# A change to a kernel

A Trainium2 kernel in raw Bass. Each change is traced through the code before it is run; then its result is given, and at the end why.

## The inputs

From the reference program:

~~~python
D_MODEL = 1024
BATCH = 1
SEQ = 512
DEPTH = 2
HEAD_DIM = 64
GM_GROUPS = 4
GM_CHUNK = 128
GM_WIDTH = GM_GROUPS * HEAD_DIM
DA_HEADS = 4
DA_QK_DIM = HEAD_DIM // 2
DA_V_DIM = HEAD_DIM
DA_QK_WIDTH = DA_HEADS * 2 * DA_QK_DIM
DA_WIDTH = DA_HEADS * DA_V_DIM
NSA_HEADS = 8
NSA_KV_GROUPS = 2
NSA_WIDTH = NSA_HEADS * HEAD_DIM
NSA_KV_WIDTH = NSA_KV_GROUPS * HEAD_DIM
CMP_LEN = 32
CMP_STRIDE = 16
CMP_HIDDEN = 256
SLC_LEN = 64
SLC_TOPK = 16
WIN = 512
FORCE_BONUS = 1000.0
Q_BLOCK = 128
SLC_Q_BLOCK = 64
D_FF = 2816
ROPE_THETA = 10000.0
EPS = 1e-6
N_MOD = 9
D_MIX = GM_WIDTH + DA_WIDTH + NSA_WIDTH
IN_WIDTHS = (GM_WIDTH, GM_WIDTH,
             DA_QK_WIDTH, DA_QK_WIDTH, DA_WIDTH,
             NSA_WIDTH, NSA_KV_WIDTH, NSA_KV_WIDTH, NSA_KV_WIDTH,
             NSA_KV_WIDTH, NSA_KV_WIDTH, NSA_KV_WIDTH, 3 * NSA_HEADS)
D_IN = 2 * GM_WIDTH + 2 * DA_QK_WIDTH + DA_WIDTH + NSA_WIDTH + 6 * NSA_KV_WIDTH + 3 * NSA_HEADS
DEPTH_2 = 1
D_MIX_2 = D_MODEL
def setup_inputs(seed=0):
    out = dict(first_inputs(seed))
    for name, value in second_inputs(seed + 1).items():
        if name != "x":
            out[name + "_2"] = value
    return out
def setup_inputs(seed=0):
    import zlib
    import numpy as np
    out = dict(_drawn_inputs(seed))
    spreads = {}
    factors = {'gm_ln_g': 5.217, 'da_lambda': 8.0, 'da_sub_g': 4.984, 'nsa_cmp_pe': 28.253}
    for name, (base, spread) in spreads.items():
        noise = np.random.default_rng([zlib.crc32(name.encode()), seed]).standard_normal(out[name].shape)
        drawn = base * np.exp(spread * noise) if base else spread * noise
        out[name] = __import__('jax').numpy.asarray(drawn.astype(out[name].dtype))
    for name, factor in factors.items():
        out[name] = (out[name] * factor).astype(out[name].dtype)
    return out
~~~

## The kernel

This version passes the check below. Parts that the changes do not touch are left out, as marked.

~~~python
import math
from contextlib import ExitStack
import numpy as np
import concourse.bass as bass
from concourse import mybir
F32 = mybir.dt.float32
U32 = mybir.dt.uint32
F32R = mybir.dt.float32r
BF16 = mybir.dt.bfloat16
ALU = mybir.AluOpType
ACT = mybir.ActivationFunctionType
X = mybir.AxisListType.X
P = 128
D = 1024
S = 512
L = 2
KD = D // P
TT = S // P
# ... lines 19 to 21 left out
NC = (S - 32) // 16 + 1
# ... lines 23 to 27 left out
TOP = 16
# ... lines 29 to 38 left out
TG, TD, TVS, TVW, TGT, NTOK = 0, 256, 512, 640, 768, 792
# ... lines 40 to 58 left out
def semaphores(nc, ctx, names, stage):
    sems = {}
    for n in names.split():
        n, _, many = n.partition("*")
        own = [ctx.enter_context(nc.semaphore(f"{stage}_{n}{k}" if many else f"{stage}_{n}")) for k in range(int(many or 1))]
        sems[n] = own if many else own[0]
    return sems
def zero(sp, sems):
    for own in sems.values():
        for s in own if isinstance(own, list) else [own]:
            sp.sem_clear(s)
class Handover:
    def __init__(self):
        self.before, self.now = None, None
    def take(self, nc, stage, names):
        ctx = ExitStack()
        self.now = (ctx, semaphores(nc, ctx, names, stage))
        return self.now[1]
# ... lines 77 to 82 left out
        self.before = self.now
# ... lines 84 to 96 left out
def first_modulation(nc, T):
    ROWS = 8
    with ExitStack() as ctx:
        M = T.sems.take(nc, "first", "lc_c lc_silu lc_const lc_x*2 lc_par m_row*8 m_dot m_ch m_pre n_sq n_sum n_root n_rstd "
                                "w_in*4 w_hi w_lo")
# ... lines 102 to 177 left out
S_SEMS = "w_in*2 w_hi w_lo w_mm "
Q_SEMS = "n_sq n_acc n_sum n_root n_rstd "
class Stream:
    def __init__(self, nc, T, M, first):
        self.nc, self.T, self.M, self.first = nc, T, M, first
    def ahead(self, sp=None, act=None, pool=None, pe=None):
        if sp is not None:
            for j in range(2):
                sp.sem_inc(self.M["w_in"][j], 32)
        if act is not None:
            act.sem_inc(self.M["w_hi"], 3)
        if pool is not None:
            pool.sem_inc(self.M["w_lo"], 5)
        if pe is not None:
            pe.sem_inc(self.M["w_mm"], 4)
    def load(self, sp, i, j):
        sp.wait_ge(self.M["w_lo"], i * 4 + j + 1)
        sp.dma_start(self.T.wraw[:, j % 2], self.T.d["wts"][self.first + i * 4 + j]).then_inc(self.M["w_in"][j % 2], 16)
    def landed(self, sp, n):
        sp.wait_ge(self.M["w_in"][n % 2], 16 * (n // 2) + 16)
    def round(self, act, i, j):
        act.wait_ge(self.M["w_in"][j % 2], i * 32 + 16 * (j // 2) + 16)
        act.wait_ge(self.M["w_mm"], i * 4 + j + 1)
        self.nc.scalar.activation(self.T.whi[:, j % 4], self.T.wraw[:, j % 2], ACT.Copy).then_inc(self.M["w_hi"], 1)
    def rest(self, pool, i, j):
        pool.wait_ge(self.M["w_hi"], i * 4 + j + 1)
        self.nc.gpsimd.tensor_tensor(self.T.wlo[:, j % 4], self.T.wraw[:, j % 2], self.T.whi[:, j % 4].bitcast(F32),
                                     ALU.subtract).then_inc(self.M["w_lo"], 1)
    def products(self, j, c, out, xh, xl, first, last):
        w = slice(c * P, (c + 1) * P)
        hi, lo = self.T.whi[:, j % 4, w], self.T.wlo[:, j % 4, w]
        self.nc.tensor.matmul(out, hi, xh, start=first, stop=False)
        self.nc.tensor.matmul(out, hi, xl, start=False, stop=False)
        return self.nc.tensor.matmul(out, lo, xh, start=False, stop=last)
# ... lines 212 to 219 left out
    def times(self, pe, i, j, out, xh, xl):
        self.slices(pe, i, j, out, [xh[:, k] for k in range(KD)], [xl[:, k] for k in range(KD)], 0, KD, True, True, None)
    def pair(self, pe, out, xh, xl, x_hi, x_lo, n=0, done=0, order=range(KD)):
        pe.wait_ge(self.M["w_lo"], n + 4)
        for at, k in enumerate(order):
# ... lines 225 to 235 left out
def keep_busy(nc, T, pe, out, n, width=S):
# ... lines 237 to 239 left out
HALVES = (slice(0, S // 2), slice(S // 2, S))
class Sums:
    def __init__(self, nc, T, M, acc, sq, ps):
        self.nc, self.T, self.M, self.acc, self.sq, self.ps = nc, T, M, acc, sq, ps
# ... lines 244 to 269 left out
    def rstd(self, dve):
# ... lines 271 to 274 left out
def token_sums(nc, T, out, x, first, last, tiles=range(TT)):
    for t in tiles:
        mm = nc.tensor.matmul(out[:, t:t + 1], x[:, t * P:(t + 1) * P], T.const[:, C_ONES:C_ONES + 1],
                              start=first and t == 0, stop=last and t == TT - 1, skip_group_check=True)
# ... lines 279 to 289 left out
        mm = nc.tensor.matmul(out[:, t * P:(t + 1) * P], T.wide[:, t * P:(t + 1) * P], T.const[:, C_IDENT:C_IDENT + P],
                              start=True, stop=True, skip_group_check=True)
    return mm
N_SEMS = "n_u n_hi n_lo "
def norm_split(nc, T, M, u, hi, lo, gain, shift, act=None, dve=None):
    slots = u.shape[1]
# ... lines 296 to 313 left out
        nc.vector.tensor_tensor(lo[:, k], x[:, k], hi[:, k].bitcast(F32), ALU.subtract).then_inc(M["x_lo"], 1)
FFN_T, PROJ_T, OUT_T = 2 * KF + 3 * KD, NZ, KD
FFN_SEMS = (N_SEMS + S_SEMS + Q_SEMS + "f_silu f_prod f_ahi f_act f_res f_par f_ch f_lam f_exp f_pre "
            "m_row*3 m_early*2 m_dot m_raw")
LAYER_T = 2 * FFN_T + PROJ_T + OUT_T
def ffn(nc, T, layer, which):
# ... lines 320 to 324 left out
    EARLY = 0 if which else 7
    ahead = which and layer + 1 < L
    col0, dots = (0, 16 * ahead) if which else (16 + 4 * EARLY, 56 - 4 * EARLY)
# ... lines 328 to 330 left out
    with ExitStack() as ctx:
        M = T.sems.take(nc, f"ffn{which}", FFN_SEMS)
# ... lines 333 to 342 left out
        c3.enter_context(nc.sbuf_tensor("f_hold" + T.tag + str(which), [P, 2 * (KF - KL), S], F32R))
# ... lines 344 to 347 left out
        with ExitStack() as c2:
            hh = c2.enter_context(nc.sbuf_tensor("f_hh" + T.tag + str(which), [P, KD, S], F32R))
            hl = c2.enter_context(nc.sbuf_tensor("f_hl" + T.tag + str(which), [P, KD, S], F32R))
# ... lines 351 to 354 left out
        W = Stream(nc, T, M, layer * LAYER_T + (FFN_T + PROJ_T + OUT_T if which else 0))
# ... lines 356 to 524 left out
def proj_mix(nc, T, layer):
    with ExitStack() as ctx:
        M = T.sems.take(nc, "proj_mix", N_SEMS + S_SEMS + "p_rope p_wt p_hi p_lo p_tmm p_tout z_act z_dve "
                                "r_w r_rot r_t1 r_rope r_ch r_var r_root r_tri r_vn r_gelu r_sq r_sg r_y r_sig "
                                "c_w1 c_pe c_zero c_mm1 c_silu c_turn c_hid c_mm2 c_k c_rot")
# ... lines 530 to 549 left out
        W = Stream(nc, T, M, layer * LAYER_T + FFN_T)
# ... lines 551 to 553 left out
        psG = ctx.enter_context(nc.psum_tensor("c_psG" + T.tag, [P, S], F32))
        psK = T.psN[:, :].rearrange("p (n c) -> p n c", n=4)
        hidden, turned = psG[:, 0:256], psG[:, 256:512].rearrange("p (a k n) -> p a k n", a=2, k=2)
# ... lines 557 to 566 left out
        with nc.Block() as block:
# ... lines 568 to 664 left out
            def _(pe):
# ... lines 666 to 674 left out
                def tokens(t):
                    for c, (c0, cn) in enumerate(chunks):
                        if t:
                            pe.wait_ge(M["p_tout"], 2 * (t - 1) + c + 1)
                        for k in range(KD):
                            if t == 0 and c == 0:
                                pe.wait_ge(M["p_lo"], k + 1)
                            xh, xl = hh[:, k, t * P:(t + 1) * P], hl[:, k, t * P:(t + 1) * P]
# ... lines 683 to 846 left out
def soft_attention(nc, T):
# ... lines 848 to 866 left out
    with ExitStack() as ctx:
        M = T.sems.take(nc, "soft_attention", "a_s a_nm a_e a_rc a_pr a_ch a_t a_te a_td a_pv a_o "
                                "a_cs a_cm a_ce a_cp a_ct a_cte a_gate b_sq b_sum b_mean b_root b_wide b_mm b_y")
# ... lines 870 to 881 left out
        rstd = sb("a_rstd", [P, 16])
# ... lines 883 to 893 left out
        with nc.Block() as block:
            @block.sync
            def _(sp):
                T.sems.zero_before(sp)
            @block.tensor
            def _(pe):
                def scores(g):
                    da, t, i, s = place(g)
                    n = P * (i + 1)
                    for h in range(2):
                        if g >= 2:
                            pe.wait_ge(M["a_e"], 2 * (g - 2) + h + 1)
                        if da:
                            p0, d = 64 * s + 32 * h, 32
                            lhs, rhs = T.z[p0:p0 + d, DQ + t, i * P:n], T.z[p0:p0 + d, DK + t, 0:n]
                        else:
                            p0, d = 64 * h, 64
                            lhs, rhs = T.z[p0:p0 + d, NQ + t, i * P:n], T.z[p0:p0 + d, (KS, KW)[s], 0:n]
                        nc.tensor.matmul(psS[:, g % 2, h, 0:n], lhs, rhs, start=True, stop=True,
                                         tile_position=(p0, 0))
                    for h in range(2):
                        mm = nc.tensor.matmul(psS[:, g % 2, h, i * P:n], T.maskb[:, 0:P], T.maskb[:, P:2 * P],
                                              start=False, stop=True, skip_group_check=True)
                        mm.then_inc(M["a_s"], 1)
# ... lines 918 to 968 left out
                def da_sums():
                    pe.wait_ge(M["b_sq"], DA_TILES)
                    for t in range(DA_TILES):
                        for i in range(TT):
                            at = SUM0 + 8 * t + 2 * i
# ... lines 974 to 1006 left out
            def _(act):
                def exps(g):
# ... lines 1009 to 1012 left out
                    for h in range(2):
                        act.wait_ge(M["a_nm"], 2 * g + h + 1)
                        at = 8 * t + 2 * i + s
# ... lines 1016 to 1019 left out
                def take_turned(g):
# ... lines 1021 to 1025 left out
                    nc.scalar.activation(PT[:, v % 2, s, 0, 0:i + 1, :].rearrange("p k q -> p (k q)"),
                                         psT[:, n % 2, 0:(i + 1) * P], ACT.Copy).then_inc(M["a_te"], 1)
# ... lines 1028 to 1045 left out
            def _(pool):
                def weigh(g):
# ... lines 1048 to 1050 left out
                    at = TGT + 3 * t + 1 + s
# ... lines 1052 to 1059 left out
            def _(dve):
# ... lines 1061 to 1074 left out
                def weights(g):
                    da, t, i, s = place(g)
                    q = g % SLOTS
                    dve.wait_ge(M["a_e"], 2 * g + 2)
                    if da:
                        n = P * (i + 1)
                        first = 8 * t + 2 * i + s
                        link(nc.vector.reciprocal(rc[:, q, 1:2], sm[:, q, 1:2]))
                        link(nc.vector.tensor_scalar(rc[:, q, 1:2], rc[:, q, 1:2], nlam[:, 0:1],
                                                     den[:, first:first + 1], ALU.mult, ALU.mult))
                        nc.vector.scalar_tensor_tensor(pb[:, q, 0, 0:n], pb[:, q, 1, 0:n], rc[:, q, 1:2],
                                                       pb[:, q, 0, 0:n], ALU.mult, ALU.add).then_inc(M["a_pr"], 1)
                    else:
                        nc.vector.reciprocal(rc[:, q], sm[:, q]).then_inc(M["a_rc"], 1)
# ... lines 1089 to 1096 left out
                def cmp_maxima(t):
# ... lines 1098 to 1107 left out
                    top = cst[:, 0].rearrange("p i r -> p (i r)").unsqueeze(2).to_broadcast([P, 2 * TT, NC])
                    nc.vector.tensor_tensor(csv, csv, top, ALU.subtract).then_inc(M["a_cm"], 1)
                def cmp_weigh(t):
# ... lines 1111 to 1113 left out
                    at = TGT + 3 * t
# ... lines 1115 to 1164 left out
        T.sems.leave()
def out_proj(nc, T, at):
    with ExitStack() as ctx:
        M = T.sems.take(nc, "out_proj", S_SEMS + Q_SEMS + "x_hi x_lo o_res o_pre")
# ... lines 1169 to 1173 left out
        W = Stream(nc, T, M, at)
        ps = ctx.enter_context(nc.psum_tensor("o_ps" + T.tag, [P, 4, S], F32))
        Q = Sums(nc, T, M, acc[:, :], sq, T.psN)
        with nc.Block() as block:
            @block.sync
            def _(sp):
                T.sems.zero_before(sp)
# ... lines 1181 to 1186 left out
            def _(act):
                W.ahead(act=act)
                for k in range(KD):
                    nc.scalar.activation(yh[:, k], T.y[:, k], ACT.Copy).then_inc(M["x_hi"], 1)
# ... lines 1191 to 1221 left out
            def _(dve):
                split(nc, M, T.y, yh, yl, dve)
                for o in range(KD):
                    dve.wait_ge(M["w_mm"], o + 5)
# ... lines 1226 to 1230 left out
        T.sems.leave()
Z_TILES = ("G0", "G1", "A0", "A1", "Q0", "K0", "PI0", "PI1", "Q1", "K1", "CH0", "CH1", "GC0", "GC1", "GB0", "GB1")
BY_DVE = ("A0", "A1", "GC0", "GC1", "GB0", "GB1")
MIX_T = 16 + KD
def second_mix(nc, T):
# ... lines 1236 to 1253 left out
    with ExitStack() as ctx:
        M = T.sems.take(nc, "second_mix", S_SEMS + "x_f x_hi x_lo p_wt v_tmm z_act z_dve "
# ... lines 1256 to 1259 left out
        xh = sb("m_xh", [P, KD, S], F32R)
        xl = sb("m_xl", [P, KD, S], F32R)
# ... lines 1262 to 1268 left out
        take = sb("k_take", [P, 2, sum(widths)])
# ... lines 1270 to 1277 left out
        first = sb("v_first", [P, 2, 16])
# ... lines 1279 to 1290 left out
        W = Stream(nc, T, M, L * LAYER_T)
# ... lines 1292 to 1304 left out
        with nc.Block() as block:
            @block.sync
            def _(sp):
                T.sems.zero_before(sp)
# ... lines 1309 to 1318 left out
            def _(pe):
                W.ahead(pe=pe)
                def scores(un):
                    hd, t, r, i, _ = place(un)
                    rows = slice(64 * r, 64 * r + 64)
                    wait_taken(pe, f"K{t}")
                    if un >= 2:
                        pe.wait_ge(M["k_sig"], 2 * (un - 1))
                    nc.tensor.matmul(psS[:, un % 2, 0:widths[i]], qk[rows, 2 * t, i * P:(i + 1) * P],
                                     qk[rows, 2 * t + 1, 0:widths[i]], start=True, stop=True)
                    pe.wait_ge(M["k_c"], 2)
                    nc.tensor.matmul(psS[:, un % 2, i * P:widths[i]], maskb[:, 0:P], maskb[:, P:2 * P], start=False,
                                     stop=True, skip_group_check=True).then_inc(M["k_s"], 1)
# ... lines 1332 to 1371 left out
                for s in range(NZ2 + 1):
# ... lines 1373 to 1375 left out
                    if 2 <= s < NZ2:
                        at = uses.index(Z_TILES[s])
                        wait_taken(pe, uses[at - 2])
# ... lines 1379 to 1437 left out
            def _(act):
                W.ahead(act=act)
                def taken_from(name, out, func=ACT.Copy):
# ... lines 1441 to 1443 left out
                    else:
                        act.wait_ge(M["w_mm"], Z_TILES.index(name) + 5)
# ... lines 1446 to 1455 left out
                def take_turned(un):
# ... lines 1457 to 1460 left out
                    nc.scalar.activation(PT[:, 0:i + 1, i * P:(i + 1) * P],
                                         psT[:, un % 2, 0:(i + 1) * P].rearrange("p (k q) -> p k q", q=P),
                                         ACT.Copy).then_inc(M["k_te"], 1)
                def diags(lo, hi):
                    for n in range(lo, hi):
                        a, tap = divmod(n, W31 - TAPS)
                        w = q1[:, Q_CAW + 31 * a + TAPS + tap:Q_CAW + 31 * a + TAPS + tap + 1]
                        nc.scalar.activation(diag[:, a, tap], ident, ACT.Copy, scale=w).then_inc(M["v_diag"], 1)
                def high(k):
                    nc.scalar.activation(xh[:, k], y[:, k], ACT.Copy).then_inc(M["x_hi"], 1)
                for k in range(KD):
                    act.wait_ge(M["x_f"], k + 1)
                    nc.scalar.activation(xh[:, k], T.xT[:, k], ACT.Copy).then_inc(M["x_hi"], 1)
                W.round(act, 0, 3)
                diags(0, 2 * (W31 - TAPS))
                for s in range(2, NZ2 + 1):
# ... lines 1477 to 1494 left out
                    if s in (6, 8):
                        a = (s - 6) // 2
                        act.wait_ge(M["v_dmm"], a + 1)
                        nc.scalar.activation(sg[:, a], psD[:, :], ACT.Copy).then_inc(M["v_dc"], 1)
# ... lines 1499 to 1507 left out
                act.wait_ge(M["w_mm"], NZ2 + 4)
# ... lines 1509 to 1517 left out
                nc.scalar.activation(T.rstd[:, :], psD[:, :], ACT.Sqrt, bias=T.eps[:, 1:2]).then_inc(M["v_root"], 1)
# ... lines 1519 to 1538 left out
                nc.scalar.activation(T.mean[:, :], psO[:, :], ACT.Copy).then_inc(M["l_msb"], 1)
            @block.gpsimd
            def _(pool):
# ... lines 1542 to 1574 left out
                nc.gpsimd.tensor_tensor(T.xT[:, KD - 1], T.xT[:, KD - 1], T.mean[:, :],
                                        ALU.subtract).then_inc(M["l_cp"], 1)
            @block.vector
            def _(dve):
                link = Chain(dve, M["v_ch"])
                def low(k, n):
                    dve.wait_ge(M["x_hi"], KD + n + 1)
                    nc.vector.tensor_tensor(xl[:, k], y[:, k], xh[:, k].bitcast(F32), ALU.subtract).then_inc(M["x_lo"], 1)
                def product(name, out, other):
                    dve.wait_ge(M["w_mm"], Z_TILES.index(name) + 5)
                    nc.vector.tensor_tensor(out, bank(name), other, ALU.mult).then_inc(M["z_dve"], 1)
                def weigh(un):
                    hd, t, r, i, cols = place(un)
                    n, at = widths[i], starts[i] + 16 * i
# ... lines 1589 to 1598 left out
                for k in range(KD + 1):
# ... lines 1600 to 1602 left out
                    if k:
                        dve.wait_ge(M["x_hi"], k)
                        nc.vector.tensor_tensor(xl[:, k - 1], T.xT[:, k - 1], xh[:, k - 1].bitcast(F32),
                                                ALU.subtract).then_inc(M["x_lo"], 1)
# ... lines 1607 to 1611 left out
                for s in range(3, NZ2 + 1):
# ... lines 1613 to 1648 left out
                    if s == 11:
# ... lines 1650 to 1659 left out
                        for n, rows, a in parts:
                            nc.vector.tensor_tensor(pooled[rows, a, 0:16], first[rows, a], pin[rows, a, PADP:PADP + 16],
                                                    ALU.subtract).then_inc(M["v_pool"], 1)
# ... lines 1663 to 1676 left out
                    if s == 15:
                        dve.wait_ge(M["v_mu"], 1)
                        for a in range(2):
                            nc.vector.tensor_tensor(h[:, a], h[:, a], psD[:, :], ALU.subtract).then_inc(M["v_cen"], 1)
# ... lines 1681 to 1683 left out
                nc.vector.reciprocal(T.rstd[:, :], T.rstd[:, :]).then_inc(M["v_rcp"], 1)
                out(1)
                dve.wait_ge(M["v_rcp"], 1)
                for a in range(2):
                    nc.vector.tensor_tensor(h[:, a], h[:, a], T.rstd[:, :], ALU.mult).then_inc(M["v_nrm"], 1)
# ... lines 1689 to 1692 left out
                dve.wait_ge(M["w_mm"], NZ2 + 5)
# ... lines 1694 to 1701 left out
                for o in range(1, KD):
# ... lines 1703 to 1707 left out
                    dve.wait_ge(M["w_mm"], NZ2 + o + 5)
# ... lines 1709 to 1711 left out
                def center(k):
                    nc.vector.tensor_tensor(T.xT[:, k], T.xT[:, k], psO[:, :], ALU.subtract).then_inc(M["l_cen"], 1)
# ... lines 1714 to 1718 left out
                dve.wait_ge(M["l_var"], 1)
                link(nc.vector.tensor_tensor(mu2, mu2, mu2, ALU.mult))
                nc.vector.tensor_tensor(T.root[:, :], colsq, mu2, ALU.subtract).then_inc(M["l_var"], 1)
                dve.wait_ge(M["l_root"], 1)
                widen(nc, T, dve, M["n_rstd"])
                dve.wait_ge(M["l_msb"], 1)
# ... lines 1725 to 1731 stand in the diff
                                     T.topv[:, 2 * n + 1].unsqueeze(1).to_broadcast(full), ALU.add))
    link(nc.vector.tensor_copy(B["ti"], T.topi[:, 2 * n:2 * n + 2]))
    link(nc.vector.max(B["best"][:, 0:8], B["cand"]))
    link.add(nc.vector.max_index(B["pos"][:, 0:8], B["best"][:, 0:8], B["cand"]))
    link(nc.vector.match_replace(B["rest"], B["best"][:, 0:8], B["cand"], -3e38))
# ... lines 1737 to 1742 stand in the diff
    eq = B["eq"]
    iota = T.const[:, C_IOTA:C_IOTA + TOP].unsqueeze(1).to_broadcast(full)
    for m in range(2):
        link.add(nc.vector.tensor_tensor(eq[:, m], B["partf"][:, m].unsqueeze(2).to_broadcast(full), iota,
                                         ALU.is_equal))
    link.wait()
    for m in range(2):
        link.add(nc.vector.tensor_tensor(eq[:, m], eq[:, m], B["ti"][:, m].unsqueeze(1).to_broadcast(full),
                                         ALU.mult))
    link.wait()
    link(nc.vector.tensor_reduce(B["key"], eq, X, ALU.add))
    link(nc.vector.scalar_tensor_tensor(B["key"][:, 0], B["key"][:, 0], float(KEYS), B["key"][:, 1],
                                        ALU.mult, ALU.add))
    link.add(nc.vector.tensor_copy(T.idx[:, n], B["key"][:, 0]))
    dve.wait_ge(M["h_exp"], n + 1)
    link(nc.vector.tensor_reduce(B["sum"], B["dif"], X, ALU.add))
# ... lines 1759 to 1782 stand in the diff
        rest, st, mv = T.rest, T.st, T.mv
        tmp = q
# ... lines 1785 to 1794 stand in the diff
        for j, s in enumerate(slot_of):
            earlier.append(user.get(s))
            user[s] = j
        psF = ctx.enter_context(nc.psum_tensor("g_psF", [P, 3, S], F32))
        psQ = ctx.enter_context(nc.psum_tensor("e_psQ", [P, 2, S], F32))
# ... lines 1800 to 1803 left out
        def landed(eng, j):
            eng.wait_ge(M["g_uv"][slot_of[j]], 16 * turn_of[j] + 16)
        with nc.Block() as block:
            @block.sync
            def _(sp):
                T.sems.zero_before(sp)
# ... lines 1810 to 1816 stand in the diff
                    sp.wait_ge(M["g_fin"], t + 1)
                    sp.dma_start(T.d["out"][t], r).then_inc(M["g_out"], 16)
                for c in range(2):
                    sp.wait_ge(M["g_fin"], TT + c)
                    sp.dma_start(T.d["out"][TT - 1, :, c * S:(c + 1) * S], r[:, c * S:(c + 1) * S]).then_inc(M["g_out"], 16)
                sp.wait_ge(M["g_out"], 16 * (TT + 1))
            @block.gpsimd
            def _(pool):
                W.ahead(pool=pool)
                for k in (5, 6):
                    nc.gpsimd.tensor_tensor(T.xT[:, k], T.xT[:, k], T.mean[:, :], ALU.subtract).then_inc(M["x_cp"], 1)
                def gather(j):
# ... lines 1829 to 1856 stand in the diff
                W.ahead(pe=pe)
                def scores(n):
                    if n == 0:
                        pe.wait_ge(M["e_keys"], 16)
                    pe.wait_ge(M["e_q"], n + 1)
                    if n >= 2:
                        pe.wait_ge(M["e_top"], n - 1)
                        pe.wait_ge(M["e_sv"], n - 1)
                    for t in range(TT):
                        mm = nc.tensor.matmul(psS[:, n % 2, t * P:(t + 1) * P], q[:, n % 2, t * P:(t + 1) * P],
                                              keys[:, n], start=True, stop=True)
                    mm.then_inc(M["e_sc"], 1)
                def turn(n):
                    t, half = divmod(n, 2)
                    pe.wait_ge(M["x_n"], 4 * half + 4)
                    if n >= 2:
                        pe.wait_ge(M["e_xo"], n - 1)
                    for k in range(4):
# ... lines 1875 to 1883 stand in the diff
                    pe.wait_ge(M["e_xo"], 2 * TT)
                    for c in range(2):
                        nc.tensor.matmul(banks[t % 2][c], aid[:, :], xtok[:, t, c * S:(c + 1) * S], start=True,
                                         stop=False, skip_group_check=True)
                def experts(s):
                    j0, size = sets[s]
                    for k in range(size):
                        j = j0 + k
                        t = j // (PH * TOP)
                        if j % (PH * TOP) == 0:
                            own_row(t)
                        landed(pe, j)
                        pe.wait_ge(M["g_diag"], j + 1)
                        for c in range(2):
                            mm = nc.tensor.matmul(banks[t % 2][c], diag[:, s % 4, k],
                                                  slots[slot_of[j]][:, D + c * S:D + (c + 1) * S], start=False,
                                                  stop=j % (PH * TOP) == PH * TOP - 1, skip_group_check=True)
                            if j == TOTAL - 1 and c == 0:
                                mm.then_inc(M["g_end"], 1)
                        mm.then_inc(M["g_mm"], 1)
                for n in range(3):
                    nc.tensor.matmul(psS[:, 1], ident, T.const[:, 0:S], start=True, stop=True)
                W.pair(pe, psQ, xh, xl, M["x_hi"], M["x_lo"])
                pe.wait_ge(M["g_al"], 1)
                turn(0)
# ... lines 1909 to 1925 stand in the diff
                W.ahead(act=act)
                def query(n):
                    act.wait_ge(M["w_mm"], n + 5)
                    if n >= 2:
                        act.wait_ge(M["e_sc"], n - 1)
                    nc.scalar.activation(q[:, n % 2], psQ[:, n % 2], ACT.Copy).then_inc(M["e_q"], 1)
                def keep(n):
                    act.wait_ge(M["e_top"], n + 1)
                    nc.scalar.activation(scores_kept[:, n], psS[:, n % 2, 2 * P:4 * P], ACT.Copy).then_inc(M["e_sv"], 1)
                def turned(n):
                    t, half = divmod(n, 2)
                    act.wait_ge(M["e_x"], n + 1)
                    nc.scalar.activation(xtok[:, t, half * S:(half + 1) * S], psX[:, half], ACT.Copy).then_inc(M["e_xo"], 1)
                def exponents(n):
                    act.wait_ge(M["h_dif"], n + 1)
                    nc.scalar.activation(B["dif"], B["dif"], ACT.Exp).then_inc(M["h_exp"], 1)
                def weights(s):
                    j0, size = sets[s]
                    act.wait_ge(M["g_dot"], j0 + size)
                    nc.scalar.activation(dot[:, s % 4, 0:size], dot[:, s % 4, 0:size],
                                         ACT.Gelu_apprx_tanh).then_inc(M["g_gelu"], 1)
                    act.wait_ge(M["g_gelu"], s + 1)
                    act.wait_ge(M["h_pick"], j0 // TOP + 1)
                    for k in range(size):
                        at = j0 % TOP + k
                        nc.scalar.activation(wgt[:, s % 4, k:k + 1], dot[:, s % 4, k:k + 1], ACT.Copy,
                                             scale=T.gates[:, j0 // TOP, at:at + 1]).then_inc(M["g_w"], 1)
                    act.wait_ge(M["g_w"], j0 + size)
                    if s >= 4:
                        act.wait_ge(M["g_mm"], sum(sets[s - 4]))
                    for k in range(size):
                        nc.scalar.activation(diag[:, s % 4, k], ident, ACT.Copy,
                                             scale=wgt[:, s % 4, k:k + 1]).then_inc(M["g_diag"], 1)
                for k in range(KD):
                    act.wait_ge(M["x_t"], k + 1)
                    nc.scalar.activation(T.xT[:, k], tmp[:, k % 2], ACT.Identity,
                                         scale=T.q1[:, Q_L1G + k:Q_L1G + k + 1],
# ... lines 1963 to 1991 stand in the diff
                    for i, s in enumerate(fours(n)):
                        weights(s)
                        if i == 1 and n % PH == 0 and n >= PH:
                            act.wait_ge(M["g_st"], n // PH)
                            nc.scalar.activation(mv[:, 2:3], mv[:, 1:2], ACT.Sqrt, bias=T.eps[:, 1:2]).then_inc(M["g_rt"], 1)
# ... lines 1997 to 2002 left out
            def _(dve):
                link = Chain(dve, M["e_ch"])
                def best(n, ts, sc):
                    at = [t * NQ2 + n for t in ts]
                    for i, m in enumerate(at):
                        link.add(nc.vector.max(T.topv[:, m, 0:8], sc[i]))
                    link.wait()
                    for i, m in enumerate(at):
                        link.add(nc.vector.match_replace(rest[:, i], T.topv[:, m, 0:8], sc[i], -3e38))
                    for i, m in enumerate(at):
# ... lines 2013 to 2020 left out
                def fresh(n):
                    dve.wait_ge(M["e_sc"], n + 1)
                    best(n, (0, 1), [psS[:, n % 2, t * P:(t + 1) * P] for t in range(2)])
                    dve.sem_inc(M["e_top"], 1)
                def kept(u):
                    t, n = divmod(u, NQ2)
                    if u == 0:
                        dve.wait_ge(M["e_sv"], NQ2)
                    best(n, (2 + t,), [scores_kept[:, n, t * P:(t + 1) * P]])
                def dots(s):
                    j0, size = sets[s]
                    if j0 == 0:
                        dve.wait_ge(M["e_xo"], 2 * TT)
                    if s >= 4:
                        dve.wait_ge(M["g_w"], sum(sets[s - 4]))
                    for k in range(size):
                        j = j0 + k
                        u = slots[slot_of[j]][:, 0:D]
                        landed(dve, j)
                        nc.vector.tensor_tensor_reduce(u, u, xtok[:, j // (PH * TOP)], 1.0, 0.0, ALU.mult, ALU.add,
                                                       dot[:, s % 4, k:k + 1]).then_inc(M["g_dot"], 1)
                def final(t):
                    dve.wait_ge(M["g_mm"], PH * TOP * (t + 1))
# ... lines 2044 to 2053 left out
                    for c in range(2):
                        nc.vector.tensor_scalar(r[:, c * S:(c + 1) * S], banks[t % 2][c], mv[:, 0:1], mv[:, 3:4],
                                                ALU.subtract, ALU.mult).then_inc(M["g_ch"], 1)
# ... lines 2057 to 2060 left out
                def last_final():
# ... lines 2062 to 2065 left out
                    dve.wait_ge(M["g_mm"], TOTAL)
# ... lines 2067 to 2072 left out
                    for c in range(2):
                        half = r[:, c * S:(c + 1) * S]
                        if c == 0:
                            link(nc.vector.tensor_scalar(half, banks[t % 2][0], mv[:, 0:1], mv[:, 3:4],
                                                         ALU.subtract, ALU.mult))
                        else:
                            dve.wait_ge(M["g_row"], 2)
                        link(nc.vector.tensor_tensor(half, half, lnp[:, 0, c * S:(c + 1) * S], ALU.mult))
                        nc.vector.tensor_tensor(half, half, lnp[:, 1, c * S:(c + 1) * S], ALU.add).then_inc(M["g_fin"], 1)
                for k in range(KD + 1):
                    if 1 <= k <= 3:
                        nc.vector.tensor_tensor(T.xT[:, k + 1], T.xT[:, k + 1], T.mean[:, :],
                                                ALU.subtract).then_inc(M["x_c"], 1)
                    if k < KD:
                        if k >= 2:
                            dve.wait_ge(M["x_n"], k - 1)
                        if 2 <= k <= 4:
                            dve.wait_ge(M["x_c"], k - 1)
                        if k in (5, 6):
                            dve.wait_ge(M["x_cp"], k - 4)
                        nc.vector.tensor_tensor(tmp[:, k % 2], T.xT[:, k], T.psN[:, :], ALU.mult).then_inc(M["x_t"], 1)
                    if k:
                        dve.wait_ge(M["x_hi"], k)
# ... lines 2096 to 2113 stand in the diff
                        if i < 2 and u < 2 * NQ2:
                            kept(u)
                        if i == 1 and n % PH == 0 and n >= PH:
                            final(n // PH - 1)
                last_final()
class Tensors:
    pass
def build(nc, d):
    T = Tensors()
    T.d = d
    T.sems = Handover()
    with ExitStack() as ctx:
        sb = lambda n, s: ctx.enter_context(nc.sbuf_tensor(n, s, F32))
        T.const = sb("const", [P, C_ALL])
        T.xT = sb("xT", [P, KD, S])
        T.q1 = sb("q1", [P, Q_ALL])
        T.eps = sb("eps", [P, 16])
        T.zero = sb("zero", [P, P])
        with ExitStack() as cw:
            T.wraw = cw.enter_context(nc.sbuf_tensor("wraw", [P, 2, D], F32))
            T.whi = cw.enter_context(nc.sbuf_tensor("whi", [P, 4, D], F32R))
            T.wlo = cw.enter_context(nc.sbuf_tensor("wlo", [P, 4, D], F32R))
            T.rstd = cw.enter_context(nc.sbuf_tensor("rstd", [P, S], F32))
            T.wide = T.rstd
# ... lines 2138 to 2142 left out
            with ExitStack() as c2:
# ... lines 2144 to 2146 left out
                T.own = s2("g_own", [P, SLOTS_OWN, 2 * D])
# ... lines 2148 to 2150 left out
                T.topv = s2("topv", [P, 2 * TT * PH, TOP])
                T.topi = s2("topi", [P, 2 * TT * PH, TOP], U32)
                T.idx = s2("idx", [P, TT * PH, TOP], U32)
                T.gates = s2("gates", [P, TT * PH, TOP])
                T.rest = s2("e_rest", [P, 2, KEYS])
                T.aid = s2("g_aid", [P, P])
                small = 0
# ... lines 2158 to 2167 stand in the diff
                T.mv = s2("g_mvb", [P, 4])
                even = -(small + 56) % 64
                s2("g_even", [P, even + 64])
                small += 56 + even + 64
                T.xh = s2("e_xh", [P, KD, S], F32R)
                T.xl = s2("e_xl", [P, KD, S], F32R)
        T.low = sb("g_low", [P, 5, 2 * D])
        sb("g_hold", [P, 2 * S + TT * D + 4096 + SLOTS_OWN * 2 * D + 2048 + 2048 + 1024 + 3072 + 256 + 128 + small])
        T.top = sb("g_top", [P, 4, 2 * D])
        peer(nc, T)
# ... lines 2178 to 2180 left out
        T.crow = s1("crow", [P, D])
        T.par = s1("par", [P, P_ALL])
        T.mod = s1("mod", [P, 80])
        T.gain = s1("gain", [P, 32])
        T.raw = s1("raw", [P, 112])
        T.lam = s1("lam", [P, 16])
# ... lines 2187 to 2207 left out
def constants():
# ... lines 2209 to 2217 left out
    for at, cos, sin, half in ((C_ROTD, C_COSD, C_SIND, 16), (C_ROTN, C_COSN, C_SINN, 32)):
# ... lines 2219 to 2222 left out
        low = p % (2 * half) < half
# ... lines 2224 to 2290 left out
                stream.append(tiles(i["w_in"][l], zc)[list(Z_ORDER)])
# ... lines 2292 to 2305 left out
    for at, n in ((Q_CAB, "conv_a_b_2"), (Q_NG, "norm_a_g_2"), (Q_NB, "norm_a_b_2"), (Q_PSC, "pool_scale_2"),
                  (Q_L1G, "ln1_g_2"), (Q_L1B, "ln1_b_2")):
# ... lines 2308 to 2329 left out
~~~

## The check

Each version is built for the chip and then run in the instruction-level simulator with its race detector on. The run must end, and the outputs must be finite and agree with the reference within bounds. A version can fail by a data race, a semaphore race, a deadlock, NaN or inf, wrong values, a read of memory that it has not written, or a refusal by the build. The simulator fills memory that was never written with NaN and refuses most reads of bytes that still belong to an earlier tile. The race detector takes semaphore waits and drains, with what follows from them, as order. Queue order serves between TensorE's matmuls and transposes, except in the row-tile case below; on another engine it does not order a compute instruction's write after an earlier compute instruction's read, whatever the distance. It also counts as data races, when nothing orders them, two engines on one PSUM bank and 32-partition quadrant, reads included; two matmuls from different row tiles of one tiling mode into one bank and quadrant; and two Pool instructions in which different Q7 cores both read or both write the same 16 partitions, the cores being counted from each operand's start partition. A wait on an engine's compute instruction covers its earlier compute instructions. Most reads of SBUF or PSUM bytes last written under another tensor's name are refused, padding included.

## Change 1, to the kernel above

~~~diff
--- before.py
+++ after.py
@@ -1725,7 +1725,7 @@
                 center(0)
                 center(1)
         T.sems.leave()
-def choose(nc, T, B, link, dve, M, n):
+def choose_best(nc, T, B, link, M, n):
     full = [P, TOP, TOP]
     link.add(nc.vector.tensor_tensor(B["cand"].rearrange("p (a b) -> p a b", b=TOP),
                                      T.topv[:, 2 * n].unsqueeze(2).to_broadcast(full),
@@ -1737,6 +1737,8 @@
     link(nc.vector.max(B["best"][:, 8:16], B["rest"]))
     link(nc.vector.max_index(B["pos"][:, 8:16], B["best"][:, 8:16], B["rest"]))
     nc.vector.tensor_scalar(B["dif"], B["best"], B["best"][:, 0:1], None, ALU.subtract).then_inc(M["h_dif"], 1)
+def choose_pick(nc, T, B, link, dve, M, n):
+    full = [P, TOP, TOP]
     link.add(nc.vector.tensor_scalar(B["part"][:, 0], B["pos"], 4, None, ALU.logical_shift_right))
     link(nc.vector.tensor_scalar(B["part"][:, 1], B["pos"], 15, None, ALU.bitwise_and))
     link(nc.vector.tensor_copy(B["partf"], B["part"]))
@@ -1759,24 +1761,46 @@
     link(nc.vector.reciprocal(B["sum"], B["sum"]))
     link(nc.vector.tensor_scalar(T.gates[:, n], B["dif"], B["sum"], None, ALU.mult))
     dve.sem_inc(M["h_pick"], 1)
-SLOTS_OWN = 4
+SLOTS_OWN = 5
+class Queries(Stream):
+    def at(self, n):
+        return n % 4 if n < 4 else n % 2
+    def load(self, sp, n):
+        sp.wait_ge(self.M["w_lo"], n + 1)
+        sp.dma_start(self.T.wraw[:, n % 2], self.T.d["wts"][self.first + n]).then_inc(self.M["w_in"][n % 2], 16)
+    def round(self, act, n):
+        act.wait_ge(self.M["w_in"][n % 2], 16 * (n // 2) + 16)
+        act.wait_ge(self.M["w_mm"], n + 1 if n < 6 else n + 3)
+        self.nc.scalar.activation(self.T.whi[:, self.at(n)], self.T.wraw[:, n % 2], ACT.Copy).then_inc(self.M["w_hi"], 1)
+    def rest(self, pool, n):
+        pool.wait_ge(self.M["w_hi"], n + 1)
+        self.nc.gpsimd.tensor_tensor(self.T.wlo[:, self.at(n)], self.T.wraw[:, n % 2],
+                                     self.T.whi[:, self.at(n)].bitcast(F32), ALU.subtract).then_inc(self.M["w_lo"], 1)
+    def part(self, pe, n, out, xh, xl, k0, k1):
+        if k0 == 0:
+            pe.wait_ge(self.M["w_lo"], n + 3)
+        for k in range(k0, k1):
+            mm = self.products(self.at(n), k, out, xh[:, k], xl[:, k], k == 0, k == KD - 1)
+        if k1 == KD:
+            mm.then_inc(self.M["w_mm"], 1)
 def peer(nc, T):
     NQ2 = 2 * PH
     GROUPS = TT * PH
-    FIRST, PAIR, FOUR = 24, 2, 4
+    FIRST, PAIR, FOUR = 88, 2, 4
     LOW, TOPS, SPARE, OWN = 5, 4, 2, SLOTS_OWN
-    EARLY = OWN + SPARE
-    SLOT0 = 5
+    PARTS = ((0, 2), (2, 4), (4, 6), (6, 8))
+    STEP0, PER = 6, len(PARTS)
+    ROWS = PAIR * PER
     TOTAL = GROUPS * TOP
     sets = ([(j, PAIR) for j in range(0, FIRST, PAIR)] + [(j, FOUR) for j in range(FIRST, TOTAL - TOP, FOUR)]
             + [(j, 1) for j in range(TOTAL - TOP, TOTAL)])
     ASETS = FIRST // PAIR
-    CHOSEN = {9: 1, 13: 2}
+    HALVES = {n: (n // 2 - 1, "best") if n % 2 == 0 else (n // 2 - 1, "pick") for n in range(STEP0, 2 * (FIRST // TOP) + 4)}
     fours = lambda n: [s for s in range(ASETS, len(sets)) if sets[s][0] // TOP == n]
     with ExitStack() as ctx:
-        M = T.sems.take(nc, "peer", S_SEMS + f"x_t x_n x_hi x_lo e_keys e_q e_sc e_sv e_top e_ch e_x e_xo x_c x_cp g_uv*{LOW + TOPS + EARLY} "
+        M = T.sems.take(nc, "peer", S_SEMS + f"x_t x_n x_hi x_lo e_keys e_q e_sc e_sv e_top e_ch e_x e_xo x_c x_cp g_uv*{LOW + TOPS + OWN + SPARE} "
                                 "g_dot g_gelu g_w g_diag g_mm g_ln g_al g_ch g_st g_cp g_rt g_fin g_out g_end g_row h_dif h_exp h_pick")
-        W = Stream(nc, T, M, L * LAYER_T + MIX_T)
+        W = Queries(nc, T, M, L * LAYER_T + MIX_T)
         B, xtok = T.B, T.xtok
         xh, xl, keys, q, scores_kept = T.xh, T.xl, T.keys, T.q, T.kept
         dot, wgt, diag, aid = T.dot, T.wgt, T.diag, T.aid
@@ -1785,10 +1809,15 @@
         lnp = keys[:, :, :].rearrange("p n k -> p (n k)").rearrange("p (a d) -> p a d", a=2)
         r = q[:, :, :].rearrange("p n t -> p (n t)")
         spare = T.xT[:, :, :].rearrange("p (s k) t -> p s (k t)", k=4)
-        early = [T.own[:, i] for i in range(OWN)] + [spare[:, i] for i in range(SPARE)]
-        late = [T.low[:, i] for i in range(LOW)] + [T.top[:, i] for i in range(TOPS)] + early
-        slots = late
-        slot_of = [LOW + TOPS + j % EARLY if j < FIRST else (j - FIRST) % len(late) for j in range(TOTAL)]
+        own0 = LOW + TOPS
+        spare0 = own0 + OWN
+        slots = ([T.low[:, i] for i in range(LOW)] + [T.top[:, i] for i in range(TOPS)]
+                 + [T.own[:, i] for i in range(OWN)] + [spare[:, i] for i in range(SPARE)])
+        early = [own0 + i for i in range(OWN)] + [2, 4] + [spare0 + i for i in range(SPARE)]
+        EARLY = len(early)
+        late = ([s for s in range(len(slots)) if s not in early]
+                + [early[(FIRST + i) % EARLY] for i in range(EARLY)])
+        slot_of = [early[j % EARLY] if j < FIRST else late[(j - FIRST) % len(late)] for j in range(TOTAL)]
         turn_of = [slot_of[:j].count(s) for j, s in enumerate(slot_of)]
         user = {}
         earlier = []
@@ -1810,7 +1839,7 @@
                 W.ahead(sp=sp)
                 sp.dma_start(keys[:, :, :], T.d["keys"]).then_inc(M["e_keys"], 16)
                 for n in range(4, NQ2):
-                    W.load(sp, n // 4, n % 4)
+                    W.load(sp, n)
                 sp.wait_ge(M["e_sc"], NQ2)
                 sp.dma_start(lnp, T.d["ln2"]).then_inc(M["g_ln"], 16)
                 for t in range(TT - 1):
@@ -1829,28 +1858,27 @@
                     pool.wait_ge(M["h_pick"], j // TOP + 1)
                     if earlier[j] is not None:
                         pool.wait_ge(M["g_mm"], earlier[j] + 1)
-                    elif j < FIRST:
-                        if slot_of[j] >= LOW + TOPS + OWN:
-                            pool.wait_ge(M["e_x"], 2 * TT)
-                            pool.wait_ge(M["x_lo"], KD)
-                    else:
-                        pool.wait_ge(M["w_mm"], NQ2 + 4)
+                    elif slot_of[j] >= spare0:
+                        pool.wait_ge(M["e_x"], 2 * TT)
+                        pool.wait_ge(M["x_lo"], KD)
+                    elif slot_of[j] < own0:
+                        pool.wait_ge(M["w_mm"], (4 if j < FIRST else NQ2) + 4)
                     nc.gpsimd.indirect_dma_start(
                         slots[slot_of[j]], None, T.d["uv"],
                         bass.IndirectOffsetOnAxis(ap=T.idx[:, j // TOP, j % TOP:j % TOP + 1], axis=0)
                     ).then_inc(M["g_uv"][slot_of[j]], 16)
-                for n in (3, 4, 5, 6):
-                    W.rest(pool, n // 4, n % 4)
-                for j in range(EARLY):
+                for n in (3, 4, 5):
+                    W.rest(pool, n)
+                for j in range(OWN):
                     gather(j)
-                W.rest(pool, 1, 3)
-                for n in range(SLOT0, NQ2):
-                    if n + 3 < NQ2:
-                        W.rest(pool, (n + 3) // 4, (n + 3) % 4)
-                    if n > SLOT0:
-                        for j in range(EARLY + PAIR * (n - SLOT0 - 1), min(EARLY + PAIR * (n - SLOT0), FIRST)):
-                            gather(j)
-                for j in range(FIRST, TOTAL):
+                W.rest(pool, 6)
+                for j in range(OWN, EARLY):
+                    gather(j)
+                W.rest(pool, 7)
+                for j in range(EARLY, TOTAL):
+                    n, at = divmod(j - EARLY + PAIR, ROWS)
+                    if at == 0 and STEP0 + n + 1 < NQ2 and n > 0:
+                        W.rest(pool, STEP0 + n + 1)
                     gather(j)
             @block.tensor
             def _(pe):
@@ -1875,9 +1903,10 @@
                         mm = nc.tensor.transpose(psX[:, half, k * P:(k + 1) * P],
                                                  T.xT[:, 4 * half + k, t * P:(t + 1) * P], ident)
                     mm.then_inc(M["e_x"], 1)
-                def query(n):
-                    pe.wait_ge(M["e_q"], n - 1)
-                    W.times(pe, n // 4, n % 4, psQ[:, n % 2], xh, xl)
+                def query(n, k0=0, k1=KD):
+                    if k0 == 0:
+                        pe.wait_ge(M["e_q"], n - 1)
+                    W.part(pe, n, psQ[:, n % 2], xh, xl, k0, k1)
                 def own_row(t):
                     if t >= 2:
                         pe.wait_ge(M["g_cp"], t - 1)
@@ -1909,17 +1938,20 @@
                 turn(1)
                 scores(0)
                 scores(1)
-                for n in range(2, NQ2 + 1):
-                    if n < NQ2:
-                        query(n)
+                for n in range(2, STEP0):
+                    query(n)
                     if n >= 3:
                         scores(n - 1)
-                    if n < SLOT0:
+                    if n < 5:
                         turn(2 * n - 2)
                         turn(2 * n - 1)
-                    if n > SLOT0:
-                        experts(n - SLOT0 - 1)
-                for s in range(NQ2 - SLOT0, len(sets)):
+                for n in range(STEP0, NQ2):
+                    scores(n - 1)
+                    for i, (k0, k1) in enumerate(PARTS):
+                        query(n, k0, k1)
+                        experts(PER * (n - STEP0) + i)
+                scores(NQ2 - 1)
+                for s in range(PER * (NQ2 - STEP0), len(sets)):
                     experts(s)
             @block.scalar
             def _(act):
@@ -1963,29 +1995,47 @@
                                          bias=T.q1[:, Q_L1B + k:Q_L1B + k + 1]).then_inc(M["x_n"], 1)
                     act.wait_ge(M["x_n"], k + 1)
                     nc.scalar.activation(xh[:, k], T.xT[:, k], ACT.Copy).then_inc(M["x_hi"], 1)
-                W.round(act, 0, 3)
+                W.round(act, 3)
                 query(0)
                 query(1)
-                W.round(act, 1, 0)
-                W.round(act, 1, 1)
+                W.round(act, 4)
+                W.round(act, 5)
                 turned(0)
                 turned(1)
-                for n in range(3, NQ2 + 1):
-                    query(n - 1)
-                    if n + 3 < NQ2:
-                        W.round(act, (n + 3) // 4, (n + 3) % 4)
-                    if n <= SLOT0:
-                        turned(2 * n - 4)
-                        turned(2 * n - 3)
-                    if n == 3:
-                        keep(0)
-                        keep(1)
-                        exponents(0)
-                    if n >= SLOT0:
-                        weights(n - SLOT0)
+                query(2)
+                turned(2)
+                turned(3)
+                keep(0)
+                keep(1)
+                exponents(0)
+                query(3)
+                turned(4)
+                turned(5)
+                keep(2)
+                query(4)
+                turned(6)
+                turned(7)
+                W.round(act, 6)
+                keep(3)
+                weights(0)
+                query(5)
+                exponents(1)
+                W.round(act, 7)
+                weights(1)
+                keep(4)
+                for n in range(STEP0, NQ2 + 1):
+                    s = PER * (n - STEP0)
+                    if n > STEP0:
+                        query(n - 1)
+                        if n + 1 < NQ2:
+                            W.round(act, n + 1)
+                        weights(s)
+                        weights(s + 1)
                     keep(n - 1)
-                    if n in CHOSEN:
-                        exponents(CHOSEN[n])
+                    for i in range(2, PER):
+                        weights(s + i)
+                        if i == 2 and n in HALVES and HALVES[n][1] == "best":
+                            exponents(HALVES[n][0])
                 for n in range(FIRST // TOP, GROUPS):
                     if n + 2 < GROUPS:
                         exponents(n + 2)
@@ -2096,18 +2146,36 @@
                         nc.vector.tensor_tensor(xl[:, k - 1], T.xT[:, k - 1], xh[:, k - 1].bitcast(F32),
                                                 ALU.subtract).then_inc(M["x_lo"], 1)
                 nc.vector.tensor_scalar(aid[:, :], ident, ALPHA, None, ALU.mult).then_inc(M["g_al"], 1)
+                def half(g, which):
+                    if which == "best":
+                        choose_best(nc, T, B, link, M, g)
+                    else:
+                        choose_pick(nc, T, B, link, dve, M, g)
                 fresh(0)
                 fresh(1)
-                choose(nc, T, B, link, dve, M, 0)
-                for n in range(3, NQ2 + 1):
-                    if n >= SLOT0:
-                        dots(n - SLOT0)
+                half(0, "best")
+                half(0, "pick")
+                fresh(2)
+                fresh(3)
+                dots(0)
+                half(1, "best")
+                dots(1)
+                fresh(4)
+                half(1, "pick")
+                for n in range(STEP0, NQ2 + 1):
+                    s = PER * (n - STEP0)
+                    if n > STEP0:
+                        dots(s + 1)
                     fresh(n - 1)
-                    if n in CHOSEN:
-                        choose(nc, T, B, link, dve, M, CHOSEN[n])
+                    dots(s + 2)
+                    if n in HALVES:
+                        half(*HALVES[n])
+                    for i in range(3, PER + 1 if n < NQ2 else PER):
+                        dots(s + i)
                 for n in range(FIRST // TOP, GROUPS):
                     if n + 2 < GROUPS:
-                        choose(nc, T, B, link, dve, M, n + 2)
+                        half(n + 2, "best")
+                        half(n + 2, "pick")
                     for i, s in enumerate(fours(n)):
                         dots(s)
                         u = 2 * (n - FIRST // TOP) + i
@@ -2158,10 +2226,11 @@
                 T.B = {}
                 for n, shape, t in (("ti", [2, TOP], F32), ("cand", [TOP * TOP], F32), ("rest", [TOP * TOP], F32),
                                     ("best", [TOP], F32), ("pos", [TOP], U32), ("dif", [TOP], F32),
-                                    ("part", [2, TOP], U32), ("partf", [2, TOP], F32), ("eq", [2, TOP, TOP], F32),
+                                    ("part", [2, TOP], U32), ("partf", [2, TOP], F32),
                                     ("key", [2, TOP], F32), ("sum", [1], F32)):
                     T.B[n] = s2("h_" + n + "b", [P] + shape, t)[tuple([slice(None)] * (1 + len(shape)))]
                     small += -(-math.prod(shape) // 8) * 8
+                T.B["eq"] = T.rstd[:, :].rearrange("p (m a b) -> p m a b", m=2, b=TOP)
                 T.dot = s2("g_dotb", [P, 4, 4])
                 T.wgt = s2("g_wgtb", [P, 4, 4])
                 T.st = s2("g_stb", [P, 2, 6])
~~~

### Trace

1. The hunks, in diff order.
- `choose` becomes `choose_best` (ends with `h_dif`) and `choose_pick` (waits `h_exp`, ends with `h_pick`). The instructions stay the same.
- `SLOTS_OWN` goes from 4 to 5. The new `Queries` stream keeps tiles 4 and up in `whi`/`wlo` slots 0 and 1.
- `FIRST` goes from 24 to 88. `PARTS`, `STEP0`, `PER` and `ROWS` are new. `CHOSEN` becomes `HALVES`, and `g_uv` gets 16 members.
- The slot lists are rebuilt, with low slots 2 and 4 joining `early`. The pool gathers get new waits and a new interleave.
- PE queries are cut into four parts with `experts` between them. ACT and DVE get new orders.
- `B["eq"]` moves onto `T.rstd`.

2. Sizes. `lnp` reshapes `keys` to 2·1024 words. With `psS` blocks of 128 keys that gives `NQ2` = 16, so `PH` = 8, `GROUPS` = 32 and `TOTAL` = 512. The hold term 3072 agrees: `topv` 1024 + `topi` 1024 + `idx` 512 + `gates` 512.

3. Weight slots. Tile m finished by PE gives `w_mm` = m+5, since `ahead` adds 4. `round(4)` waits 5 (tile 0 done, slot 0) and `round(5)` waits 6 (tile 1). `round(6)` waits n+3 = 9, which is tile 4, the last user of slot 0. `round(15)` waits 18, which is tile 13. `rest(m)` gives `w_lo` = m+3, and `part` waits n+3. `load(n)` waits n+1, that is `rest(n-2)`, the last reader of that `wraw` half. The reuse is ordered.

4. Do gathers into low slots 2 and 4 hit live weights? `g_low` lies over `wraw` (2·D), `whi` (4·D) and `wlo` (4·D). Slot 2 is therefore `whi[2:4]` and slot 4 is `wlo[2:4]`. Their first gathers, j = 5 and 6, take `pool.wait_ge(M["w_mm"], (4 if j < FIRST else NQ2) + 4)`, which is 8: tile 3 is done. From tile 4 on, `at(n)` gives only 0 or 1, so nothing returns there. Reads go through `T.low`, the name the gather writes.

5. Slot rotation. `early` = [9..13, 2, 4, 14, 15], nine entries. `88 % 9` = 7, so `late` = [0,1,3,5,6,7,8] + [14,15,9,...,13,2,4]. j = 88..94 wait `w_mm` ≥ 20, when all tiles are done. j = 95 takes slot 14, last used by j = 79, and waits `g_mm` ≥ 80. j = 96 follows j = 80. `earlier` covers each reuse.

6. `eq` on `T.rstd`: 2·16·16 = 512 words, exactly its width. In the printed lines only the widening at the end of `second_mix` used those bytes, and its product `T.psN` is read by DVE before the first `choose_pick`. Each `eq` read follows DVE writes under the `rstd` name.

7. Space. SBUF grows by 8192 − 2048 = 6144 bytes. `small` is 696 + 56 + 80 = 832 words, and the hold follows it. `C_ALL` and `Q_ALL` are left out, so the total cannot be formed. The Trainium skill's SBUF page leaves about 208 KiB per partition after the descriptor scratch. The printed part fits, and the remainder stays open.

8. Start-up, run by hand. ACT reaches `keep(2)` needing `e_top` 3, which DVE's `fresh(2)` gives after `half(0, "pick")`. That pick needs `h_exp` 1 from `exponents(0)`, which ACT issues just after `keep(1)`. `dots(0)` needs `e_xo` 8, and `turned(7)` comes before `weights(0)`. `half(1, "pick")` waits `h_exp` 2; ACT issues `exponents(1)` after `weights(0)` and `query(5)`. PE's `query(5)` needs `w_lo` 8, from `rest(5)`, which stands before any gather. Nothing circular turns up in this part.

9. Middle step n = 6: PE does `scores(5)`, then parts of query 6 with sets 0 to 3. Pool has done `rest(6)` before gather 5 and `rest(7)` before gather 9. ACT's `keep(5)` matches `fresh(5)`. DVE's `dots(2)` needs gathers 4 and 5, both issued.

10. Which groups are chosen? Explicitly: `half(0, ...)` and `half(1, ...)`. Then `HALVES` runs over `range(STEP0, 2 * (FIRST // TOP) + 4)`. `FIRST // TOP` = 88 // 16 = 5, so the range is 6..13:
- n = 6, 7: group 2
- n = 8, 9: group 3
- n = 10, 11: group 4
- n = 12, 13: group 5

At n = 14, 15 and 16 `if n in HALVES` is false. The late loop is `for n in range(FIRST // TOP, GROUPS)` with `half(n + 2, "best")`, and its first n = 5 chooses group 7. Who chooses group 6? No line does. The replaced code had groups 0, 1 and 2, then n = 1 chose 3, without a gap.

11. Semaphore effect. `h_dif` rises by one per `choose_best`, so it is 6 after groups 0 to 5. ACT has run `exponents` 0 to 5, giving `h_exp` = 6. In the late loop at n = 5 ACT calls `exponents(7)`, which does `act.wait_ge(M["h_dif"], n + 1)`, that is ≥ 8. DVE runs `choose_best` for group 7 and brings `h_dif` to 7. It then enters `choose_pick`, which stops at `dve.wait_ge(M["h_exp"], n + 1)`, again ≥ 8, with `h_exp` at 6. ACT waits for an eighth `h_dif` that DVE could give only in its next iteration, and DVE waits for ACT.

12. Could something else supply the counts? `h_dif` is incremented only in `choose_best`, `h_exp` only in `exponents`, and `h_pick` only at the end of `choose_pick`. The DVE loops from `STEP0` on that call `half` are printed, and so are ACT's `exponents` calls up to that point. Pool confirms the stall: `gather(96)` belongs to group 6 and waits `h_pick` ≥ 7, while `h_pick` stays at 6. PE then waits for `g_diag` for row 88, and `sp` for `g_fin`. Even without the ACT/DVE cycle, only 31 picks would be made, and group 31 waits for 32.

13. Remaining places. B buffers between best and pick: `fresh` and `dots` write `T.rest`, `topv`, `topi`, `dot` and slots, not `B`, so `pos` and `best` survive. Set ranges: 44 pairs, then (496−88)/4 = 102 fours, then 16 singles. Group 5 has two fours at 88 and 92, and gate columns 8..15 stay inside the group.

14. Weighing. The slot overlays, weight reuse and `eq` move are closed by their waits. The skipped group 6 stops ACT and DVE on every schedule, once the query phase ends. An SBUF overflow at build is possible but not supported by printed numbers. The forecast is a hang.

Verdict before the run: it deadlocks (chance of passing: 3 in 100).

### Result

The version deadlocked.

~~~text
DeadlockException: Deadlock detected!
simulate(): machine quiescent with 19 timeline(s) still parked — deadlock:
  Core 0: DVE waits for ACT, ACT waits for DVE.
  The program has branches, so an instruction said to be still to come may never run.
  Core 0: DVE is stuck at I-24282 (TensorReduce, kernel.py:1760): peer_h_exp (Sem169) is 6 and must be >= 8. ACT I-21901 (Activation, kernel.py:1973) would add 1, but ACT is stuck at it; 24 more instructions would add to it.
  Core 0: ACT is stuck at I-21901 (Activation, kernel.py:1973): peer_
~~~

## Trying a fix

Steps 10 and 11 found it: `HALVES` ends at n = 13, so group 6 is never chosen. The message's `peer_h_exp` at 6, needing 8, is DVE's pick of group 7 at line 1760. The ACT line is cut after `peer_`. The repair must schedule group 6.

~~~diff
--- before.py
+++ after.py
@@ -1796,5 +1796,5 @@
             + [(j, 1) for j in range(TOTAL - TOP, TOTAL)])
     ASETS = FIRST // PAIR
-    HALVES = {n: (n // 2 - 1, "best") if n % 2 == 0 else (n // 2 - 1, "pick") for n in range(STEP0, 2 * (FIRST // TOP) + 4)}
+    HALVES = {n: (n // 2 - 1, "best") if n % 2 == 0 else (n // 2 - 1, "pick") for n in range(STEP0, 2 * (FIRST // TOP) + 6)}
     fours = lambda n: [s for s in range(ASETS, len(sets)) if sets[s][0] // TOP == n]
     with ExitStack() as ctx:
~~~

Group 6 gets its best half at n = 14, just after `fresh(13)` writes its last `topv` row, and its pick at n = 15. ACT reads the same table, so `h_dif`, `h_exp` and `h_pick` reach 7 before the late loop takes group 7. No storage is added. The remaining risk is a race or wrong value in the late slot rotation, which the hang hid; the printed waits cover each reuse. Chance of passing: 88 in 100.

The patched version passed the check.

The run confirms the forecast: with the range carried to n = 15, the patched version ends with no deadlock or race reported and its values in bounds; it was not run on a chip. It cures the fault and gives up nothing of the change: `FIRST` at 88, the five own slots and the four-part queries stay. The late loop could choose group 6 before group 7 instead, a place no run tested.

## Why change 1 failed

The rule comes from the code: a wait for n + 1 needs n + 1 increments, one per group without a gap. Before the change, prologue, table and late loop gave 0, then 1 and 2, then 3 onward, so the counts matched the group numbers. A chip would hang too (not run): the Trainium skill's page on debugging hangs lists unsatisfiable semaphore waits as a cause.

The trace in hindsight. The forecast before the run was right. Step 10 decided it by listing the groups, and step 11 holds as well. Step 6 is false in "In the printed lines only the widening at the end of `second_mix` used those bytes": printed lines there also write `T.rstd` by the `ACT.Sqrt` activation and `nc.vector.reciprocal`, and read it in the product with `h[:, a]`. Its claim about the widening rests on the left-out body of `widen`. Step 7 left the space total open; the result settles it, since the failing version was built and simulated. The patched version keeps the slot overlays, weight reuse and `eq` on `T.rstd`, so the check objects to none of them.

To carry over. When a change moves part of a counted sequence into a table built from a range, list the groups given by the prologue, the table and the late loop, and check that every group appears once before comparing the semaphore counts.
